# A change to a kernel

A Trainium2 kernel in raw Bass. Each change is traced through the code before it is run; then its result is given, and at the end why.

## The inputs

From the reference program:

~~~python
D_MODEL = 1024
BATCH = 1
SEQ = 512
DEPTH = 1
CHUNK = 64
GMLP_BLOCK = 128
GMLP_GROUPS = 8
GMLP_WIDTH = D_MODEL
GMLP_GROUP_WIDTH = GMLP_WIDTH // GMLP_GROUPS
HEAD_DIM = 64
N_HEADS = D_MODEL // HEAD_DIM
N_KV_HEADS = 4
WINDOW = 128
WINDOW_CHUNKS = WINDOW // CHUNK
ATTN_WIDTH = N_HEADS * HEAD_DIM
KV_WIDTH = N_KV_HEADS * HEAD_DIM
IN_SPLITS = (GMLP_WIDTH, GMLP_WIDTH, ATTN_WIDTH, KV_WIDTH, KV_WIDTH, D_MODEL, D_MODEL)
IN_WIDTH = sum(IN_SPLITS)
N_GROUPS = 4
EXPERTS_PER_GROUP = 8
N_EXPERTS = N_GROUPS * EXPERTS_PER_GROUP
TOP_K = 2
D_EXPERT = D_MODEL // 2
EPS = 1e-6
NEG_INF = -1e30
kernel_name = "hybrid_gmlp_swa_hmoe_block"
_drawn_inputs = setup_inputs
def setup_inputs(seed: int = 0) -> dict:
    key = jax.random.key(seed)
    ks = jax.random.split(key, 24)
    f32 = jnp.float32
    L = DEPTH
    def nrm(k, shape, scale):
        return jax.random.normal(k, shape, f32) * scale
    return {
        "x": nrm(ks[0], (BATCH, SEQ, D_MODEL), 1.0),
        "norm_mix_g": 1.0 + nrm(ks[1], (L, D_MODEL), 0.02),
        "w_in": nrm(ks[2], (L, D_MODEL, IN_WIDTH), D_MODEL ** -0.5),
        "gate_bias": nrm(ks[3], (L, 2 * D_MODEL), 0.1),
        "gmlp_ln_g": 1.0 + nrm(ks[4], (L, GMLP_WIDTH), 0.02),
        "gmlp_ln_b": nrm(ks[5], (L, GMLP_WIDTH), 0.02),
        "gmlp_w_s": nrm(ks[6], (L, GMLP_GROUPS, GMLP_BLOCK, GMLP_BLOCK), 0.5 * GMLP_BLOCK ** -0.5),
        "gmlp_b_s": 1.0 + nrm(ks[7], (L, GMLP_GROUPS, GMLP_BLOCK), 0.1),
        "attn_sinks": nrm(ks[8], (L, N_HEADS), 0.5),
        "w_branch_a": nrm(ks[9], (L, GMLP_WIDTH, D_MODEL), GMLP_WIDTH ** -0.5),
        "w_branch_b": nrm(ks[10], (L, ATTN_WIDTH, D_MODEL), ATTN_WIDTH ** -0.5),
        "w_out": nrm(ks[11], (L, D_MODEL, D_MODEL), D_MODEL ** -0.5),
        "norm_ffn_g": 1.0 + nrm(ks[12], (L, D_MODEL), 0.02),
        "w_router_group": nrm(ks[13], (L, D_MODEL, N_GROUPS), D_MODEL ** -0.5),
        "b_router_group": nrm(ks[14], (L, N_GROUPS), 0.01),
        "w_router_expert": nrm(ks[15], (L, D_MODEL, N_EXPERTS), D_MODEL ** -0.5),
        "b_router_expert": nrm(ks[16], (L, N_EXPERTS), 0.01),
        "w_gate": nrm(ks[17], (L, N_EXPERTS, D_MODEL, D_EXPERT), D_MODEL ** -0.5),
        "w_up": nrm(ks[18], (L, N_EXPERTS, D_MODEL, D_EXPERT), D_MODEL ** -0.5),
        "w_down": nrm(ks[19], (L, N_EXPERTS, D_EXPERT, D_MODEL), D_EXPERT ** -0.5),
        "norm_final_g": 1.0 + nrm(ks[20], (D_MODEL,), 0.02),
    }
def setup_inputs(seed=0):
    import zlib
    import numpy as np
    out = dict(_drawn_inputs(seed))
    spreads = {}
    factors = {'gmlp_ln_g': 3.913,
     'gmlp_ln_b': 4.912,
     'attn_sinks': 3.509,
     'b_router_group': 4.166,
     'b_router_expert': 3.314,
     'norm_final_g': 2.95}
    for name, (base, spread) in spreads.items():
        noise = np.random.default_rng([zlib.crc32(name.encode()), seed]).standard_normal(out[name].shape)
        drawn = base * np.exp(spread * noise) if base else spread * noise
        out[name] = __import__('jax').numpy.asarray(drawn.astype(out[name].dtype))
    for name, factor in factors.items():
        out[name] = (out[name] * factor).astype(out[name].dtype)
    return out
~~~

## The kernel

This version passes the check below. Parts that the changes do not touch are left out, as marked.

~~~python
from collections import namedtuple
from contextlib import ExitStack
import numpy as np
import concourse.bass as bass
from concourse import mybir
F32 = mybir.dt.float32
F32R = mybir.dt.float32r
BF16 = mybir.dt.bfloat16
I32 = mybir.dt.int32
ALU = mybir.AluOpType
ACT = mybir.ActivationFunctionType
AX = mybir.AxisListType
P = 128
# ... lines 14 to 17 left out
def build_block(nc, x, norm_mix_g, w_in, gate_bias, gmlp_ln_g, gmlp_ln_b, gmlp_w_s, gmlp_b_s,
# ... lines 19 to 21 left out
    _, SEQ, D = x.shape
    TT = SEQ // P
    KT = D // P
    GROUPS = gmlp_w_s.shape[1]
    H = attn_sinks.shape[1]
    KVW = (w_in.shape[2] - 5 * D) // 2
    HD = D // H
    KVH = KVW // HD
    REP = H // KVH
    CHUNKS = SEQ // HD
    NG = w_router_group.shape[2]
    NE = w_router_expert.shape[2]
    EPG = NE // NG
    DE = w_gate.shape[3]
# ... lines 36 to 43 left out
    FIXED = 4
# ... lines 45 to 55 left out
    OVER_AT = FIXED // 2 + 1
# ... lines 57 to 62 left out
    base = -(-nc.sbuf_base // 64) * 64
    def at(name, shape, dt, kb):
        return nc.alloc_sbuf_tensor_at(name, shape, dt, offset=base + int(kb * KB))
# ... lines 66 to 97 left out
    gbuf = [at(f"gbuf{b}", [P, SEQ], F32, 214 + 2 * b) for b in range(2)]
    vec_rows = at("vec_rows", [5 * KT, P], F32, 214)
    ident = at("ident", [P, P], F32, 218)
    small = at("small", [P, 220], F32, 218.5)
    R = [at(f"R{u}", [P, 8 * DE], F32, kb) for u, kb in enumerate((0, 32, 48, 64, 16, 80, 144, 160))]
# ... lines 103 to 113 stand in the diff
    ffn_g = at("ffn_g", [P, D], F32, 192)
# ... lines 115 to 118 left out
    onehot = at("onehot", [P, TT, 2 * P], F32R, 192)
# ... lines 120 to 126 left out
    row_iota = at("row_iota", [P, 2 * P], F32, 213)
# ... lines 128 to 137 left out
    mean_sq, rstd, root_work = col(TT), col(TT), col(TT)
# ... lines 139 to 142 left out
    row_first, row_second = row_both[:, 0:TT], row_both[:, TT:2 * TT]
# ... lines 144 to 152 left out
    sel, cand = (temp(f"route_p{i}", [P, 2, TT, NE]) for i in range(2))
    picked = at("picked", [P, TT, NE], BF16, 205)
    spaced_iota = at("spaced_iota", [P, 2 * P], F32, 204)
# ... lines 156 to 162 left out
    earlier = at("earlier", [P, P], BF16, 199)
# ... lines 164 to 168 left out
    ov_expert = at("ov_expert", [1, OV_TILES], I32, 199.75)
# ... lines 170 to 175 stand in the diff
        by_side = ctx.enter_context(nc.psum_tensor("by_side", [P, 2, 512], F32))
        high_banks = [ctx.enter_context(nc.psum_tensor(f"bank{i}", [P, 512], F32)) for i in range(5, 8)]
        bank = low_banks + [by_side[:, side, :] for side in range(2)] + high_banks
        def sem(name):
            return ctx.enter_context(nc.semaphore(name))
        WIDE, TALL = 4, 8
# ... lines 182 to 234 left out
        ident_made, iota_made, route_iotas_made = sem("ident_made"), sem("iota_made"), sem("route_iotas_made")
# ... lines 236 to 250 left out
        pv_done, att_ready, merged_ready, h_ready = (
            sem(n) for n in ("pv_done", "att_ready", "merged_ready", "h_ready"))
# ... lines 253 to 255 left out
        hn_hi_ready, hn_lo_ready = sem("hn_hi_ready"), sem("hn_lo_ready")
# ... lines 257 to 263 left out
        Line = namedtuple("Line", "row_step onehot_ready pack_done pack_a pack_b gate_done up_done silu_ready rows_ready "
                          "rows_turned actT_ready y_left down_done y_hi_ready y_lo_ready weights_turned "
                          "row_weight_ready onehotT_ready spread_done h_added")
        main = Line(*(sem(name) for name in Line._fields))
        over = Line(*(sem("over_" + name) for name in Line._fields))
        ysq_summed, y_gained, out_stored = sem("ysq_summed"), sem("y_gained"), sem("out_stored")
        final_g_psum, final_g_ready = sem("final_g_psum"), sem("final_g_ready")
# ... lines 271 to 277 stand in the diff
        gate_half_done, up_half_done, down_half_done = (sem(f"{name}_half_done") for name in ("gate", "up", "down"))
        last_loaded = [sem(f"last_loaded{c}") for c in range(4)]
        def wait_unit_used(eng, c):
# ... lines 281 to 292 left out
            elif c % 2 == 0:
                eng.wait_ge(half_used, 3 + (c - WO) // 2)
# ... lines 295 to 300 stand in the diff
            return 4 if i in QUAD_ROUNDS else 2
# ... lines 302 to 305 left out
        FINAL_TOKENS = ((0, 1), (1, 2), (2, 4))
# ... lines 307 to 309 left out
        def slots_of(i, m):
            ks = [step_at[i, m, a] for a in range(experts_of(i) // 2)]
            return [(k % 4, sum(PARTED.get(q, 32) for q in range(k % 4, k + 1, 4))) for k in ks]
# ... lines 313 to 319 left out
        def _(sp):
# ... lines 321 to 360 left out
            for c in range(2, UNITS - 2):
                load_unit(c)
                if c == GB + 3:
                    sp.wait_ge(att_ready, STEPS)
                    sp.dma_start(h_tok[:, :, :], x[0].rearrange("(t p) d -> p t d", p=P)).then_inc(x_reloaded, 16)
                    for dst, src in ((ffn_g[:, :], norm_ffn_g[0].partition_broadcast(P)),
                                     (w_router[:, :, 0:NG], w_router_group[0].rearrange("(c p) n -> p c n", p=P)),
                                     (w_router[:, :, NG:NR], w_router_expert[0].rearrange("(c p) n -> p c n", p=P)),
# ... lines 369 to 374 stand in the diff
            sp.dma_start(R[0][:, 0:4 * DE], flat(w_up, 2)[:, 0:4 * DE]).then_inc(spare_loaded, 16)
# ... lines 376 to 382 left out
            sp.dma_start(R[1][:, 6 * DE:8 * DE], flat(w_up, 3)[:, 6 * DE:8 * DE]).then_inc(spare_loaded, 16)
# ... lines 384 to 392 stand in the diff
                n_over = sp.value_load(ov_count[0:1, 0:1], min_val=0, max_val=OV_TILES)
# ... lines 394 to 470 left out
        def _(pool):
# ... lines 472 to 481 left out
            pool.iota(first_row[:, :], pattern=[[ROWS, NE]], base=0, channel_multiplier=0,
                      allow_small_or_imprecise_dtypes=True).then_inc(route_iotas_made, 1)
            pool.iota(ov_iota[:, :], pattern=[[1, NE]], base=0, channel_multiplier=0,
                      allow_small_or_imprecise_dtypes=True).then_inc(route_iotas_made, 1)
            pool.iota(spaced_iota[:, :], pattern=[[int(SPACED), FIXED], [1, ROWS]], base=0, channel_multiplier=0,
                      allow_small_or_imprecise_dtypes=True).then_inc(route_iotas_made, 1)
            pool.iota(spaced_row[:, :], pattern=[[int(SPACED) // P, NE]], base=0, channel_multiplier=0,
                      allow_small_or_imprecise_dtypes=True).then_inc(route_iotas_made, 1)
            pool.memset(all_ones[:, :], 1.0).then_inc(route_iotas_made, 1)
            turns = place_at.rearrange("q (b j) -> q b j", b=RUNS)
            pool.iota(turns[:, :, 0:4], pattern=[[4, RUNS], [1, 4]], base=HEAVY, channel_multiplier=0,
                      allow_small_or_imprecise_dtypes=True).then_inc(route_iotas_made, 1)
            pool.iota(turns[:, :, 4:], pattern=[[HEAVY_RUN, RUNS], [1, HEAVY_RUN]], base=0, channel_multiplier=0,
                      allow_small_or_imprecise_dtypes=True).then_inc(route_iotas_made, 1)
# ... lines 496 to 501 stand in the diff
                for _ in range(n):
                    pe.matmul(bank[3][:, 0:P], ident[:, :], ident[:, :], start=True, stop=True)
# ... lines 504 to 719 left out
            def keep_warm(n):
# ... lines 721 to 727 stand in the diff
                dst = bank[5][:, t * NE:(t + 1) * NE]
                pe.matmul(dst, all_ones[:, :], spaced_row[:, :], start=True, stop=False)
                for tp in range(t + 1):
                    mm = pe.matmul(dst, earlier[:, :] if tp == t else all_ones[:, :],
                                   picked[:, tp, :], start=False, stop=(tp == t))
            mm.then_inc(ranks_done, 1)
# ... lines 734 to 765 stand in the diff
                    for t in range(TT):
                        for part in (hn_hi, hn_lo):
                            mm = pe.matmul(bank[PACK_BANKS[c // 2]][:, (c % 2) * 2 * P:(c % 2 + 1) * 2 * P],
                                           part[:, t, c, :], onehot[:, t, :],
# ... lines 770 to 788 stand in the diff
                w = P // n_e
                for c in range(KT):
                    if gathered is not None and c % 4 == 0:
                        pe.wait_ge(line.pack_b if c else line.pack_a, gathered)
# ... lines 793 to 799 stand in the diff
                        mm.then_inc(half_done, 1)
                mm.then_inc(done, 1)
# ... lines 802 to 814 left out
            def project_down(line, slots, i, added, half_done=None):
                pe.wait_ge(line.actT_ready, i + 1)
                for slot, loaded in slots:
                    pe.wait_ge((slot_loaded if line is main else over_slot_loaded)[slot], loaded)
                n_e = 2 * len(slots)
                w = P // n_e
                dones = line.y_left, line.down_done
                if half_done is not None:
                    if i == 0:
                        pe.wait_ge(spare_loaded, 48)
                    else:
                        pe.wait_ge(line.h_added, added + 1)
                    for c in range(FT):
                        for n in range(2):
                            for s in range(n_e):
                                w_s = R[2 * slots[s // 2][0] + s % 2][:, c * D:(c + 1) * D]
                                if i == s == 0:
                                    w_s = first_down[c // 2][:, c % 2 * D:(c % 2 + 1) * D]
                                mm = pe.matmul(bank[5 + n][s * w:(s + 1) * w, :], actT[:, c, s * w:(s + 1) * w],
                                               w_s[:, n * 512:(n + 1) * 512],
                                               start=(c == 0), stop=(c == FT - 1))
                            if c == FT - 1:
                                mm.then_inc(dones[n], 1)
                        if c == FT // 2 - 1:
                            mm.then_inc(half_done, 1)
                    return
                for n, done in enumerate(dones):
                    if added is not None:
                        pe.wait_ge(line.h_added, added + n)
                    for c in range(FT):
                        for s in range(n_e):
                            mm = pe.matmul(bank[5 + n][s * w:(s + 1) * w, :], actT[:, c, s * w:(s + 1) * w],
                                           R[2 * slots[s // 2][0] + s % 2][:, c * D + n * 512:c * D + (n + 1) * 512],
                                           start=(c == 0), stop=(c == FT - 1))
                    mm.then_inc(done, 1)
# ... lines 850 to 861 left out
            def spread(line, i, n, odd):
# ... lines 863 to 865 left out
                for t in range(TT):
                    if n == 1 and t == TT - 1:
                        pe.wait_ge(line.h_added, 8 * i + 1)
                    dst = bank[SPREAD_BANKS[n][t]][:, :]
# ... lines 870 to 878 left out
            def low_final(j):
                n, t, b = FINAL[j]
                pe.matmul(bank[b][:, :], onehotT[LAST % 2][:, t * P:(t + 1) * P], y_lo[:, n * 512:(n + 1) * 512],
# ... lines 882 to 895 stand in the diff
                        spread(main, i - 1, n, 1 - odd)
                    pe.wait_ge(main.h_added, 8 * i)
                    with pe.If(n_over > 0):
                        with pe.Fori(0, OV_PAIRS // 4) as j:
                            for q in range(4):
# ... lines 901 to 910 left out
                                pe.wait_ge(over.h_added, 8 * o + 8)
                        gather_rows(over, OV_PAIRS // 2 + 1)
                        pe.wait_ge(over.pack_a, OV_PAIRS + 2)
# ... lines 914 to 928 stand in the diff
                if i in (0, OVER_AT):
                    fill(256)
                if i not in (0, OVER_AT):
                    pe.wait_ge(main.onehotT_ready, i + 1)
# ... lines 933 to 951 stand in the diff
            pe.wait_ge(main.h_added, 8 * (last - 1))
            project(main, slots_of(last, 0), odd, bank[0], main.gate_done, packed=None if odd else last + 1)
# ... lines 954 to 996 left out
        def _(act):
# ... lines 998 to 1122 left out
            def copy_hgT(t, half):
                act.wait_ge(hgT_psum, t + 1)
                act.activation(hgT[t // 2][:, 4 * half:4 * half + 4, (t % 2) * P:(t % 2 + 1) * P],
                               bank[4 + 2 * (t % 2) + half][:, :].rearrange("p (c q) -> p c q", c=4),
                               ACT.Copy).then_inc(hgT_c if half else hgT_a, 1)
# ... lines 1128 to 1130 left out
            square_h(1, 1)
# ... lines 1132 to 1138 stand in the diff
            scale_h(0)
# ... lines 1140 to 1148 left out
            act.wait_ge(route_sub, 2)
# ... lines 1150 to 1179 stand in the diff
                act.activation(actT[:, :, :], bank[4][:, :].rearrange("p (c q) -> p c q", c=FT),
                               ACT.Copy).then_inc(line.actT_ready, 1)
            def high_y(line, i, odd, n):
                act.wait_ge((line.y_left, line.down_done)[n], i + 1)
                act.activation(y_hi[:, n * 512:(n + 1) * 512], bank[5 + n][:, :], ACT.Copy,
                               scale=row_weight[odd]).then_inc(line.y_hi_ready, 1)
            def turn_and_scale(line, i, odd):
                copy_actT(line, i)
                scale_rows(line, i, odd)
            def scale_rows(line, i, odd):
# ... lines 1190 to 1197 stand in the diff
                    with act.If(n_over > 0):
                        with act.Fori(0, OV_PAIRS // 2) as g:
                            copy_pack(over, g)
# ... lines 1201 to 1212 stand in the diff
            for n in range(2):
                act.activation(final_g[:, n * 512:(n + 1) * 512], bank[1 + 3 * n][:, :], ACT.Copy).then_inc(final_g_ready, 1)
            act.activation(x_root[:, 0:1], eps_col, ACT.Sqrt)
            copy_actT(main, LAST)
# ... lines 1217 to 1250 left out
        def _(dve):
            steps = [0]
            def then(instruction):
                instruction.then_inc(dve_step, 1)
                steps[0] += 1
                dve.wait_ge(dve_step, steps[0])
# ... lines 1257 to 1503 left out
            copy_hgT(2)
# ... lines 1505 to 1515 stand in the diff
                return a[:, 0:n].unsqueeze(1).to_broadcast([P, TT, n])
# ... lines 1517 to 1522 left out
            dve.wait_ge(route_iotas_made, 10)
# ... lines 1524 to 1557 left out
            rows_of = row_both.rearrange("p (k t) -> p k t", k=2)
            def pick_rows(values):
# ... lines 1560 to 1592 stand in the diff
                then(dve.tensor_reduce(p_group, gexp[:, :, :], AX.X, ALU.add))
# ... lines 1594 to 1600 stand in the diff
                dve.tensor_copy(count[:, :], bank[6][:, 0:NE]).then_inc(ranks_read, 1)
                dve.wait_ge(ranks_read, 1)
            def make_weights(line, numbers, made):
                for t in range(TT):
                    dve.tensor_scalar(weight_a[:, t, :], numbers[:, :], row_first[:, t:t + 1], w_first[:, t:t + 1],
                                      ALU.is_equal, ALU.mult).then_inc(line.row_step, 1)
                    if t:
                        dve.wait_ge(line.row_step, made + 3 * t)
                    dve.tensor_scalar(weight_b[:, :], numbers[:, :], row_second[:, t:t + 1], w_second[:, t:t + 1],
                                      ALU.is_equal, ALU.mult).then_inc(line.row_step, 1)
                    dve.wait_ge(line.row_step, made + 3 * t + 2)
                    dve.tensor_tensor(weight_a[:, t, :], weight_a[:, t, :], weight_b[:, :], ALU.add).then_inc(line.row_step, 1)
                dve.wait_ge(line.row_step, made + 12)
            def make_onehot(line, g, made):
                make_weights(line, row_iota, made)
                dve.tensor_scalar(onehot[:, :, :], weight_a[:, :, :], 0.0, None, ALU.is_gt).then_inc(line.onehot_ready, 1)
                dve.tensor_scalar(row_both, row_both, -2.0 * P, None, ALU.add).then_inc(line.row_step, 1)
# ... lines 1618 to 1625 stand in the diff
                then(dve.scalar_tensor_tensor(out=delta[:, :], in0=count[:, :], scalar=float(NE), in1=expert_iota[:, :],
                                              op0=ALU.mult, op1=ALU.add))
                then(dve.tensor_tensor(sort_cmp[:, :, :], delta[:, rest].unsqueeze(1).to_broadcast([P, SORTED, SORTED]),
                                       delta[:, rest].unsqueeze(2).to_broadcast([P, SORTED, SORTED]), ALU.is_gt))
# ... lines 1630 to 1637 left out
            def final_rows():
# ... lines 1639 to 1662 left out
                src, dst, shift = scan_a, scan_b, 1
                while shift < NE:
                    dve.tensor_copy(dst[:, 0:shift], src[:, 0:shift])
                    then(dve.tensor_tensor(dst[:, shift:], src[:, shift:], src[:, 0:NE - shift], ALU.add))
                    src, dst, shift = dst, src, 2 * shift
# ... lines 1668 to 1670 left out
                then(dve.tensor_tensor(delta[:, :], delta[:, :], base_row[:, :], ALU.subtract))
                then(dve.tensor_tensor(delta[:, :], delta[:, :], cap[:, :], ALU.subtract))
                then(dve.tensor_tensor(beyond[:, :, :], beyond[:, :, :], wide_e(delta), ALU.mult))
# ... lines 1674 to 1679 stand in the diff
# ... lines 1680 to 1682 left out
            def row_weights(line, i, odd):
                dve.wait_ge(line.weights_turned, i + 1)
                dve.tensor_reduce(row_weight[odd], bank[7][:, :], AX.X, ALU.add).then_inc(line.row_weight_ready, 1)
# ... lines 1686 to 1692 left out
            def low_y(line, i, odd, halves=(0, 1)):
                dve.wait_ge(line.row_weight_ready, i + 1)
                for n in halves:
                    dve.wait_ge(line.y_hi_ready, 2 * i + n + 1)
                    dve.scalar_tensor_tensor(out=y_lo[:, n * 512:(n + 1) * 512], in0=bank[5 + n][:, :], scalar=row_weight[odd],
                                             in1=y_hi[:, n * 512:(n + 1) * 512].bitcast(F32), op0=ALU.mult,
                                             op1=ALU.subtract).then_inc(line.y_lo_ready, 1)
            def add_rows(line, i):
                for n in range(2):
                    for t in range(TT):
# ... lines 1703 to 1716 stand in the diff
                    sort_experts()
                if i == OVER_AT:
                    n_over = dve.value_load(ov_count[0:1, 0:1], min_val=0, max_val=OV_TILES)
                    dve.wait_ge(main.h_added, 8 * (i - 1))
                    add_rows(main, i - 1)
                    dve.wait_ge(main.h_added, 8 * i)
                    with dve.If(n_over > 0):
# ... lines 1724 to 1726 left out
                        with dve.Fori(0, OV_PAIRS // 2) as g:
                            make_onehot(over, g + 1, 13 * g + 1)
                            copy_pack(over, g)
                            for odd in range(2):
# ... lines 1731 to 1735 left out
                                dve.wait_ge(over.h_added, 8 * o + 8)
                                dve.memset(root_work, 0.0).then_inc(over_pair_free, 1)
                        dve.tensor_scalar(row_both, row_both, AHEAD + 2 * P * (1 + OV_PAIRS // 2), None, ALU.add).then_inc(over.row_step, 1)
                        dve.wait_ge(over.row_step, 13 * (OV_PAIRS // 2) + 2)
# ... lines 1740 to 1759 stand in the diff
            add_rows(main, LAST - 1)
            dve.wait_ge(main.h_added, 8 * LAST)
# ... lines 1762 to 1768 left out
            def final_mean(group):
                t0, t1 = FINAL_TOKENS[group]
                part = slice(t0, t1)
# ... lines 1772 to 1817 left out
        args.append(nc.dram_tensor(name, a.shape, mybir.dt.from_np(a.dtype), kind="ExternalInput").ap())
# ... lines 1819 to 1823 left out
~~~

## The check

Each version is built for the chip and then run in the instruction-level simulator with its race detector on. The run must end, and the outputs must be finite and agree with the reference within bounds. A version can fail by a data race, a semaphore race, a deadlock, NaN or inf, wrong values, a read of memory that it has not written, or a refusal by the build. The simulator fills memory that was never written with NaN and refuses most reads of bytes that still belong to an earlier tile.

## Change 1, to the kernel above

~~~diff
--- before.py
+++ after.py
@@ -103,11 +103,13 @@
     first_gate = at("first_gate", [P, 8 * DE], F32, 8)
     gate_rest = at("gate_rest", [P, 2 * DE], F32, 200)
     first_down = [at(f"first_down{half}", [P, 4 * DE], F32, kb) for half, kb in enumerate((24, 136))]
-    hn_hi = at("hn_hi", [P, TT, KT, P], F32R, 96)
-    hn_lo = at("hn_lo", [P, TT, KT, P], F32R, 112)
+    hn = at("hn", [P, TT, KT, P], F32, 96)
+    hn_lo = at("hn_lo", [P, TT, KT, P], F32R, 96)
+    hn_hi = at("hn_hi", [P, TT, KT, P], F32R, 112)
     hg = at("hg", [P, TT, KT, P], F32, 128)
     hgT = [at(f"hgT{j}", [P, KT, 2 * P], F32, 144 + 8 * j) for j in range(2)]
-    packT = at("packT", [P, KT, 2 * P], F32, 128)
+    packT = at("packT", [P, 2, KT, P], F32, 128)
+    rows = at("rows", [P, KT * P], F32, 132)
     y_hi = at("y_hi", [P, D], F32R, 136)
     y_lo = at("y_lo", [P, D], F32R, 140)
     h_tok = at("h_tok", [P, TT, D], F32, 176)
@@ -170,6 +172,9 @@
     ov_count = at("ov_count", [1, 1], I32, 199.8125)
     order = at("order", [1, NE], I32, 199.875)
     place_at = at("place_at", [1, RUNS * (4 + HEAVY_RUN)], F32, 219.375)
+    token_number = at("token_number", [P, TT], F32, 219.625)
+    row_token = at("row_token", [P, 3], I32, 219.6875)
+    hn_rows = nc.dram_tensor("hn_rows", [SEQ + 1, D], F32, kind="Internal").ap()
     ctx = ExitStack()
     with ctx:
         low_banks = [ctx.enter_context(nc.psum_tensor(f"bank{i}", [P, 512], F32)) for i in range(3)]
@@ -271,7 +276,9 @@
         y_mean_ready, y_root_ready = sem("y_mean_ready"), sem("y_root_ready")
         y_rstd_ready, last_spread = sem("y_rstd_ready"), sem("last_spread")
         result_low, result_high = sem("result_low"), sem("result_high")
-        ranks_read, first_onehot, first_weights = sem("ranks_read"), sem("first_onehot"), sem("first_weights")
+        ranks_read, first_weights = sem("ranks_read"), sem("first_weights")
+        hn_ready, hn_stored, mask_step, masks_ready = (sem(n) for n in ("hn_ready", "hn_stored", "mask_step", "masks_ready"))
+        tokens_summed, row_token_ready, rows_landed = (sem(n) for n in ("tokens_summed", "row_token_ready", "rows_landed"))
         rows_left, rows_right, left_turned, right_turned = (
             sem(n) for n in ("rows_left", "rows_right", "left_turned", "right_turned"))
         ordered, spare_loaded = sem("ordered"), sem("spare_loaded")
@@ -295,6 +302,8 @@
             else:
                 eng.wait_ge(dve_tile_done, 16 + 4 * ((c - WO) // 2 + 1))
         PACK_BANKS = (2, 3, 7, 4)
+        def packs_done(line, g):
+            return 4 * g - 6 if line is main else 4 * g
         SPREAD_BANKS = ((2, 3, 5, 6), (7, 0, 1, 2))
         FINAL = ((0, 0, 2), (0, 1, 3), (0, 2, 0), (0, 3, 1), (1, 0, 7), (1, 1, 4), (1, 2, 5), (1, 3, 6))
         def experts_of(i):
@@ -369,6 +378,8 @@
                                      (b_router[:, 0:NG], b_router_group[0].partition_broadcast(P)),
                                      (b_router[:, NG:NR], b_router_expert[0].partition_broadcast(P))):
                         sp.dma_start(dst, src).then_inc(late_loaded, 16)
+            sp.wait_ge(ident_made, 2)
+            sp.dma_start(hn_rows[0:1, :].rearrange("o (a n) -> (o a) n", n=HD), ident[HD:HD + D // HD, 0:HD]).then_inc(hn_stored, 16)
             wait_unit_used(sp, WO - 2)
             sp.dma_start(first_gate[:, :], flat(w_gate, 0)).then_inc(slot_loaded[0], 16)
             sp.dma_start(first_down[0][:, :], flat(w_down, 0)[:, 0:4 * DE]).then_inc(slot_loaded[2], 16)
@@ -384,9 +395,11 @@
             sp.dma_start(R[5][:, :], flat(w_down, 1)).then_inc(slot_loaded[2], 16)
             sp.wait_ge(dve_tile_done, 24)
             sp.dma_start(R[7][:, :], flat(w_gate, 3)).then_inc(slot_loaded[3], 16)
+            for t in range(TT):
+                sp.wait_ge(hn_ready, t + 1)
+                sp.dma_start(hn_rows[1 + t * P:1 + (t + 1) * P, :], hn[:, t, :, :].rearrange("p c q -> p (c q)")).then_inc(hn_stored, 16)
             sp.wait_ge(logits_done, TT)
             sp.dma_start(R[6][:, :], flat(w_gate, 2)).then_inc(slot_loaded[3], 16)
-            sp.wait_ge(hn_lo_ready, TT)
             sp.dma_start(first_down[1][:, :], flat(w_down, 0)[:, 4 * DE:8 * DE]).then_inc(spare_loaded, 16)
             def load_overflow():
                 sp.wait_ge(routed, 1)
@@ -496,6 +509,19 @@
             pool.wait_ge(route_iotas_made, 9)
             pool.affine_select(out=earlier[:, :], in_=all_ones[:, :], compare_op=ALU.is_gt, fill=0.0, base=0,
                                pattern=[[1, P]], channel_multiplier=-1).then_inc(route_iotas_made, 1)
+            pool.iota(token_number[:, :], pattern=[[P, TT]], base=1, channel_multiplier=1,
+                      allow_small_or_imprecise_dtypes=True).then_inc(route_iotas_made, 1)
+            def fetch_rows(r):
+                if r:
+                    pool.wait_ge(left_turned, r)
+                    pool.wait_ge(right_turned, r)
+                pool.wait_ge(row_token_ready, r + 1)
+                pool.indirect_dma_start(out=rows[:, :], out_offset=None, in_=hn_rows[:, :],
+                                        in_offset=bass.IndirectOffsetOnAxis(ap=row_token[:, r:r + 1], axis=0)
+                                        ).then_inc(rows_landed, 16)
+            pool.wait_ge(hn_stored, 16 * (TT + 1))
+            for r in range(3):
+                fetch_rows(r)
         @block.tensor
         def _(pe):
             def idle_products(n):
@@ -721,7 +747,7 @@
                 for _ in range(n):
                     pe.matmul(bank[4][:, :], ident[:, :], h_tok[:, 0, 0:512], start=True, stop=True)
             keep_warm(5)
-            pe.wait_ge(route_iotas_made, 10)
+            pe.wait_ge(route_iotas_made, 11)
             pe.wait_ge(picked_ready, 1)
             pe.wait_ge(h_ready, 2 * TT)
             for t in range(TT):
@@ -734,32 +760,17 @@
             for t in range(TT):
                 mm = pe.matmul(bank[6][:, 0:NE], all_ones[:, :], picked[:, t, :], start=(t == 0), stop=(t == TT - 1))
             mm.then_inc(ranks_done, 1)
-            def gather_first():
-                def add_part(part, t, c):
-                    last = part is hn_lo and t == TT - 1
-                    mm = pe.matmul(bank[PACK_BANKS[c // 2]][:, (c % 2) * 2 * P:(c % 2 + 1) * 2 * P],
-                                   part[:, t, c, :], onehot[:, t, :], start=(part is hn_hi and t == 0 and c % 2 == 0),
-                                   stop=last, skip_group_check=True)
-                    if last and c % 2 == 1:
-                        mm.then_inc(main.pack_done, 1)
-                def add_high(t):
-                    pe.wait_ge(first_onehot, t + 1)
-                    pe.wait_ge(hn_hi_ready, t + 1)
-                    for c in range(KT):
-                        add_part(hn_hi, t, c)
-                def add_low(t):
-                    pe.wait_ge(hn_lo_ready, t + 1)
-                    for c in range(KT):
-                        add_part(hn_lo, t, c)
-                add_high(0)
-                add_low(0)
-                for t in range(1, TT):
-                    add_high(t)
-                add_low(1)
-                pe.wait_ge(hn_lo_ready, TT)
-                for c in range(KT):
-                    for t in (2, 3):
-                        add_part(hn_lo, t, c)
+            def number_rows(r, b):
+                pe.wait_ge(masks_ready, TT * (r + 1))
+                for t in range(TT):
+                    mm = pe.matmul(bank[b][:, 0:1], onehot[:, t, r % 2 * P:(r % 2 + 1) * P].bitcast(F32), token_number[:, t:t + 1],
+                                   start=(t == 0), stop=(t == TT - 1))
+                mm.then_inc(tokens_summed, 1)
+            def turn_fetched(r, n, b):
+                pe.wait_ge(rows_landed, 16 * (r + 1))
+                for c in range(4 * n, 4 * n + 4):
+                    mm = pe.transpose(bank[b][:, c % 4 * P:(c % 4 + 1) * P], rows[:, c * P:(c + 1) * P], ident[:, :])
+                mm.then_inc((left_turned, right_turned)[n], 1)
             def gather_rows(line, g):
                 pe.wait_ge(line.onehot_ready, g)
                 for c in range(KT):
@@ -770,19 +781,19 @@
                                            start=(t == 0 and part is hn_hi), stop=(t == TT - 1 and part is hn_lo))
                     if c % 2 == 1:
                         mm.then_inc(line.pack_done, 1)
-            def gather_half(r, n):
+            def gather_half(n):
                 for part in (hn_hi, hn_lo):
                     for t in range(TT):
-                        mm = pe.matmul(bank[2 + n][:, :], onehot[:, t, r * P:(r + 1) * P],
+                        mm = pe.matmul(bank[2 + n][:, :], onehot[:, t, P:2 * P],
                                        part[:, t, 4 * n:4 * n + 4, :].rearrange("p c q -> p (c q)"),
                                        start=(part is hn_hi and t == 0), stop=(part is hn_lo and t == TT - 1))
                 mm.then_inc(main.pack_done, 1)
-            def turn_gathered(r, n):
-                pe.wait_ge((rows_left, rows_right)[n], r + 1)
+            def turn_gathered(n):
+                pe.wait_ge((rows_left, rows_right)[n], 1)
                 for c in range(4 * n, 4 * n + 4):
-                    mm = pe.transpose(bank[2 + n][:, c % 4 * P:(c % 4 + 1) * P], packT[:, c, r * P:(r + 1) * P], ident[:, :])
+                    mm = pe.transpose(bank[2 + n][:, c % 4 * P:(c % 4 + 1) * P], rows[:, c * P:(c + 1) * P], ident[:, :])
                 mm.then_inc((left_turned, right_turned)[n], 1)
-            def project(line, slots, odd, dst, done, packed=None, half_done=None, part_of=None, gathered=None):
+            def project(line, slots, side, dst, done, packed=None, half_done=None, part_of=None, gathered=None):
                 for slot, loaded in slots:
                     pe.wait_ge((slot_loaded if line is main else over_slot_loaded)[slot], loaded)
                 n_e = 2 * len(slots)
@@ -793,7 +804,7 @@
                     if packed is not None and c % 2 == 0:
                         pe.wait_ge(line.pack_b if c // 2 % 2 else line.pack_a, packed + c // 4)
                     for s in range(n_e):
-                        mm = pe.matmul(dst[s * w:(s + 1) * w, :], packT[:, c, odd * P + s * w:odd * P + (s + 1) * w],
+                        mm = pe.matmul(dst[s * w:(s + 1) * w, :], packT[:, side, c, s * w:(s + 1) * w],
                                        part_of(s, c) if part_of else R[2 * slots[s // 2][0] + s % 2][:, c * DE:(c + 1) * DE],
                                        start=(c == 0), stop=(c == KT - 1))
                     if half_done is not None and (c == KT // 2 - 1 or half_done is up_half_done and c == KT // 4 - 1):
@@ -882,14 +893,17 @@
                           start=False, stop=True).then_inc(last_spread, 1)
             def fill(n, b=3):
                 pe.matmul(bank[b][:, 0:n], ident[:, :], h_tok[:, 0, 0:n], start=True, stop=True)
-            keep_warm(1)
-            gather_first()
+            number_rows(0, 0)
+            keep_warm(2)
+            number_rows(1, 1)
+            keep_warm(2)
+            for n in range(2):
+                turn_fetched(0, n, 2 + n)
             for i in range(LAST):
                 odd = i % 2
+                side = odd if i > 2 else 0
                 if i == OVER_AT:
                     n_over = pe.value_load(ov_count[0:1, 0:1], min_val=0, max_val=OV_TILES)
-                    for n in range(2):
-                        turn_gathered(1, n)
                     pe.wait_ge(main.pack_a, 4)
                     pe.wait_ge(main.pack_b, 4)
                     for n in range(2):
@@ -914,15 +928,22 @@
                         pe.wait_ge(over.pack_b, OV_PAIRS + 2)
                 elif i >= 2:
                     pe.wait_ge(main.h_added, 8 * (i - 1))
-                project(main, slots_of(i, 0), odd, bank[0], main.gate_done, packed=None if odd or i == 2 else i + 1,
+                project(main, slots_of(i, 0), side, bank[0], main.gate_done, packed=None if odd or i < 4 else i + 1,
                         half_done=gate_half_done if i < 3 else None, part_of=None if i else first_gate_part,
-                        gathered=3 if i == 2 else None)
+                        gathered=i + 1 if i < 4 else None)
                 if i == 0:
                     pe.wait_ge(first_weights, 1)
                 turn_weights(main, odd)
-                project(main, slots_of(i, 1), odd, bank[1], main.up_done, half_done=None if i else up_half_done)
+                if i == 1:
+                    number_rows(2, 2)
+                project(main, slots_of(i, 1), side, bank[1], main.up_done, half_done=None if i else up_half_done)
+                if i == 1:
+                    pe.wait_ge(row_token_ready, 3)
                 if i not in (0, OVER_AT):
                     spread(main, i - 1, 0, 1 - odd)
+                elif i == 0:
+                    for n in range(2):
+                        turn_fetched(1, n, 2 + n)
                 else:
                     fill(512)
                 turn_rows(main, i)
@@ -933,19 +954,21 @@
                     spread(main, i - 1, 1, 1 - odd)
                 if i == 0:
                     pe.wait_ge(ranks_read, 1)
+                if i == 1:
+                    pe.wait_ge(main.h_added, 2)
+                    turn_fetched(2, 0, 3)
+                    pe.wait_ge(main.actT_ready, 2)
+                    turn_fetched(2, 1, 4)
+                project_down(main, slots_of(i, 2), i, 8 * (i - 1) + 3 if i else None, None if i > 1 else down_half_done)
                 if i == 2:
                     pe.wait_ge(main.h_added, 8 * i)
+                    pe.wait_ge(main.onehot_ready, 1)
+                    pe.wait_ge(hn_lo_ready, TT)
                     for n in range(2):
-                        gather_half(1, n)
-                project_down(main, slots_of(i, 2), i, 8 * (i - 1) + 3 if i else None, None if i > 1 else down_half_done)
-                if i == 1:
-                    pe.wait_ge(main.h_added, 8 * i)
-                    pe.wait_ge(main.onehot_ready, 1)
+                        gather_half(n)
                     for n in range(2):
-                        gather_half(0, n)
-                    for n in range(2):
-                        turn_gathered(0, n)
-                elif odd:
+                        turn_gathered(n)
+                elif odd and i > 1:
                     pe.wait_ge(main.h_added, 8 * i)
                     gather_rows(main, i // 2 + 1)
             last, odd = LAST, LAST % 2
@@ -1132,7 +1155,9 @@
             def scale_h(t):
                 act.wait_ge(rstd_ready, t // 2 + 1)
                 act.wait_ge(hg_ready, TT + t + 1)
-                act.activation(hn_hi[:, t, :, :], hg[:, t, :, :], ACT.Copy, scale=rstd[:, t:t + 1]).then_inc(hn_hi_ready, 1)
+                act.activation(hn[:, t, :, :], hg[:, t, :, :], ACT.Copy, scale=rstd[:, t:t + 1]).then_inc(hn_ready, 1)
+            def high_h(t):
+                act.activation(hn_hi[:, t, :, :], hn[:, t, :, :], ACT.Copy).then_inc(hn_hi_ready, 1)
             copy_hgT(0, 0)
             copy_hgT(1, 0)
             square_h(1, 2)
@@ -1150,30 +1175,24 @@
             act.activation(r4[5], r4[5], ACT.Exp).then_inc(route_exp, 1)
             def copy_pack(line, g):
                 for c in (0, 4):
-                    act.wait_ge(line.pack_done, 4 * g + c // 2 + 1)
-                    act.activation(packT[:, c:c + 2, :], bank[PACK_BANKS[c // 2]][:, :].rearrange("p (c q) -> p c q", c=2),
+                    act.wait_ge(line.pack_done, packs_done(line, g) + c // 2 + 1)
+                    act.activation(packT[:, :, c:c + 2, :].rearrange("p o c q -> p c o q"),
+                                   bank[PACK_BANKS[c // 2]][:, :].rearrange("p (c o q) -> p c o q", c=2, o=2),
                                    ACT.Copy).then_inc(line.pack_a, 1)
-            def copy_rows(r, n):
-                act.wait_ge(main.pack_done, 4 + 2 * r + n + 1)
-                act.activation(packT[:, 4 * n:4 * n + 4, r * P:(r + 1) * P],
-                               bank[2 + n][:, :].rearrange("q (c p) -> q c p", c=4),
-                               ACT.Copy).then_inc((rows_left, rows_right)[n], 1)
-            def copy_turned(r, n):
+            def copy_rows(n):
+                act.wait_ge(main.pack_done, n + 1)
+                act.activation(rows[:, n * 512:(n + 1) * 512], bank[2 + n][:, :], ACT.Copy).then_inc((rows_left, rows_right)[n], 1)
+            def copy_turned(r, n, b):
                 act.wait_ge((left_turned, right_turned)[n], r + 1)
-                act.activation(packT[:, 4 * n:4 * n + 4, r * P:(r + 1) * P],
-                               bank[2 + n][:, :].rearrange("p (c q) -> p c q", c=4),
+                if 0 < r < 3:
+                    act.wait_ge(main.up_done, r)
+                act.activation(packT[:, r // 3, 4 * n:4 * n + 4, :], bank[b][:, :].rearrange("p (c q) -> p c q", c=4),
                                ACT.Copy).then_inc((main.pack_a, main.pack_b)[n], 1)
-            def expert_pair(line, i, odd, gathered=False):
+            def silu_rows(line, i):
                 act.wait_ge(line.gate_done, i + 1)
                 act.activation(silu_g[:, :], bank[0][:, :], ACT.Silu).then_inc(line.silu_ready, 1)
-                if gathered:
-                    copy_actT(line, i)
-                    for n in range(2):
-                        copy_rows(1, n)
-                    scale_rows(line, i, odd)
-                    for n in range(2):
-                        copy_turned(1, n)
-                    return
+            def expert_pair(line, i, odd):
+                silu_rows(line, i)
                 turn_and_scale(line, i, odd)
             def copy_actT(line, i):
                 act.wait_ge(line.rows_turned, i + 1)
@@ -1190,8 +1209,7 @@
                 act.wait_ge(line.row_weight_ready, i + 1)
                 for n in range(2):
                     high_y(line, i, odd, n)
-            act.wait_ge(h_ready, 8)
-            copy_pack(main, 0)
+            copy_turned(0, 0, 2)
             for i in range(LAST):
                 if i == OVER_AT:
                     n_over = act.value_load(ov_count[0:1, 0:1], min_val=0, max_val=OV_TILES)
@@ -1201,12 +1219,30 @@
                             for odd in range(2):
                                 expert_pair(over, 2 * g + odd, odd)
                         copy_pack(over, OV_PAIRS // 2)
-                expert_pair(main, i, i % 2, i == 2)
+                if i > 2:
+                    expert_pair(main, i, i % 2)
+                    if i % 2:
+                        copy_pack(main, i // 2 + 1)
+                    continue
+                silu_rows(main, i)
+                if i == 0:
+                    copy_turned(1, 0, 2)
+                if i == 2:
+                    act.wait_ge(main.up_done, 3)
+                    high_h(0)
+                    high_h(1)
+                copy_actT(main, i)
                 if i == 1:
-                    copy_rows(0, 0)
-                    copy_turned(0, 0)
-                elif i % 2:
-                    copy_pack(main, i // 2 + 1)
+                    copy_turned(2, 0, 3)
+                if i == 2:
+                    high_h(2)
+                    high_h(3)
+                scale_rows(main, i, i % 2)
+                if i == 2:
+                    for n in range(2):
+                        copy_rows(n)
+                    for n in range(2):
+                        copy_turned(3, n, 2 + n)
             act.wait_ge(main.gate_done, LAST + 1)
             act.activation(silu_g[:, :], bank[0][:, :], ACT.Silu).then_inc(main.silu_ready, 1)
             act.wait_ge(final_g_psum, 1)
@@ -1505,11 +1541,8 @@
             norm_h(1)
             def low_h(t):
                 dve.wait_ge(hn_hi_ready, t + 1)
-                dve.scalar_tensor_tensor(out=hn_lo[:, t, :, :], in0=hg[:, t, :, :], scalar=rstd[:, t:t + 1],
-                                         in1=hn_hi[:, t, :, :].bitcast(F32), op0=ALU.mult,
-                                         op1=ALU.subtract).then_inc(hn_lo_ready, 1)
-            low_h(0)
-            low_h(1)
+                dve.tensor_tensor(hn_lo[:, t, :, :], hn[:, t, :, :], hn_hi[:, t, :, :].bitcast(F32),
+                                  ALU.subtract).then_inc(hn_lo_ready, 1)
             def wide_t(a, n):
                 return a.unsqueeze(2).to_broadcast([P, TT, n])
             def wide_e(a, n=NE):
@@ -1560,33 +1593,27 @@
                 then(dve.tensor_tensor(cand[:, :, :, :], sel[:, :, :, :],
                                        values.unsqueeze(1).to_broadcast([P, 2, TT, NE]), ALU.mult))
                 then(dve.tensor_reduce(rows_of, cand[:, :, :, :], AX.X, ALU.add))
-            def pick_rows_of(values, t0, t1):
-                then(dve.tensor_tensor(cand[:, :, t0:t1, :], sel[:, :, t0:t1, :],
-                                       values[:, t0:t1, :].unsqueeze(1).to_broadcast([P, 2, t1 - t0, NE]), ALU.mult))
-                then(dve.tensor_reduce(rows_of[:, :, t0:t1], cand[:, :, t0:t1, :], AX.X, ALU.add))
             dve.wait_ge(choices_spread, 2)
             dve.wait_ge(ranks_done, 1)
             ranks = bank[5][:, 0:TT * NE].rearrange("p (t e) -> p t e", t=TT)
-            def first_rows(t):
-                dve.tensor_scalar(onehot[:, t, :], spaced_iota[:, :], row_first[:, t:t + 1], None,
-                                  ALU.is_equal).then_inc(main.row_step, 1)
-            def second_rows(t):
-                dve.wait_ge(main.row_step, t + 1)
-                dve.scalar_tensor_tensor(out=onehot[:, t, :], in0=spaced_iota[:, :], scalar=row_second[:, t:t + 1],
-                                         in1=onehot[:, t, :].bitcast(F32), op0=ALU.is_equal,
-                                         op1=ALU.add).then_inc(first_onehot, 1)
-            pick_rows_of(ranks, 0, 1)
-            first_rows(0)
-            second_rows(0)
-            pick_rows_of(ranks, 1, TT)
-            first_rows(1)
-            first_rows(2)
-            second_rows(1)
-            first_rows(3)
-            second_rows(2)
-            second_rows(3)
-            for t in range(2, TT):
-                low_h(t)
+            def mask_rows(r, numbers):
+                cols = slice(r % 2 * P, (r % 2 + 1) * P)
+                for t in range(TT):
+                    dve.tensor_scalar(onehot[:, t, cols], numbers[:, cols], row_first[:, t:t + 1], None,
+                                      ALU.is_equal).then_inc(mask_step, 1)
+                for t in range(TT):
+                    dve.wait_ge(mask_step, TT * r + t + 1)
+                    dve.scalar_tensor_tensor(out=onehot[:, t, cols], in0=numbers[:, cols], scalar=row_second[:, t:t + 1],
+                                             in1=onehot[:, t, cols].bitcast(F32), op0=ALU.is_equal,
+                                             op1=ALU.add).then_inc(masks_ready, 1)
+            def number_rows(r, b):
+                dve.wait_ge(tokens_summed, r + 1)
+                dve.tensor_copy(row_token[:, r:r + 1], bank[b][:, 0:1]).then_inc(row_token_ready, 1)
+            pick_rows(ranks)
+            mask_rows(0, spaced_iota)
+            number_rows(0, 0)
+            mask_rows(1, spaced_iota)
+            number_rows(1, 1)
             def first_group_weights():
                 dve.wait_ge(route_exp, 2)
                 dve.tensor_scalar(v1, gap, 1.0, None, ALU.add)
@@ -1594,7 +1621,7 @@
                 then(dve.tensor_tensor(v1, v1, p_group, ALU.mult))
                 then(dve.reciprocal(w_first, v1))
                 then(dve.tensor_tensor(w_second, gap, w_first, ALU.mult))
-                make_weights(main, spaced_iota, 4)
+                make_weights(main, spaced_iota, 0)
                 dve.memset(root_work, 0.0).then_inc(first_weights, 1)
                 then(dve.tensor_copy(rank[:, :, :], ranks))
                 dve.wait_ge(ranks_done, 2)
@@ -1618,8 +1645,9 @@
                 dve.wait_ge(line.row_step, made + 13)
             def copy_pack(line, g):
                 for c in (2, 6):
-                    dve.wait_ge(line.pack_done, 4 * g + c // 2 + 1)
-                    dve.tensor_copy(packT[:, c:c + 2, :], bank[PACK_BANKS[c // 2]][:, :].rearrange("p (c q) -> p c q", c=2)
+                    dve.wait_ge(line.pack_done, packs_done(line, g) + c // 2 + 1)
+                    dve.tensor_copy(packT[:, :, c:c + 2, :].rearrange("p o c q -> p c o q"),
+                                    bank[PACK_BANKS[c // 2]][:, :].rearrange("p (c o q) -> p c o q", c=2, o=2)
                                     ).then_inc(line.pack_b, 1)
             def sort_experts():
                 rest = slice(FIXED, NE)
@@ -1674,6 +1702,7 @@
                 then(dve.tensor_tensor(em[:, :, :], rank[:, :, :], wide_e(base_row), ALU.add))
                 then(dve.tensor_tensor(em[:, :, :], em[:, :, :], beyond[:, :, :], ALU.add))
                 pick_rows(em[:, :, :])
+                mask_rows(2, row_iota)
                 then(dve.tensor_tensor(ov_cmp[:, :, :], sums[0:1, :].unsqueeze(1).to_broadcast([1, OV_TILES, NE]),
                                        ov_iota[:, 0:OV_TILES].unsqueeze(2).to_broadcast([1, OV_TILES, NE]), ALU.is_le))
                 then(dve.tensor_reduce(ov_id[:, 0:OV_TILES], ov_cmp[:, :, :], AX.X, ALU.add))
@@ -1703,14 +1732,13 @@
                         dve.wait_ge(line.spread_done, 8 * i + TT * n + t + 1)
                         part = h_tok[:, t, n * 512:(n + 1) * 512]
                         dve.tensor_tensor(part, bank[SPREAD_BANKS[n][t]][:, :], part, ALU.add).then_inc(line.h_added, 1)
-            def copy_right_rows():
-                dve.wait_ge(main.pack_done, 6)
-                dve.tensor_copy(packT[:, 4:8, 0:P], bank[3][:, :].rearrange("q (c p) -> q c p", c=4)).then_inc(rows_right, 1)
-            def copy_right_turned():
-                dve.wait_ge(right_turned, 1)
-                dve.tensor_copy(packT[:, 4:8, 0:P], bank[3][:, :].rearrange("p (c q) -> p c q", c=4)).then_inc(main.pack_b, 1)
+            def copy_right(r, b):
+                dve.wait_ge(right_turned, r + 1)
+                if r:
+                    dve.wait_ge(main.up_done, r)
+                dve.tensor_copy(packT[:, 0, 4:8, :], bank[b][:, :].rearrange("p (c q) -> p c q", c=4)).then_inc(main.pack_b, 1)
             AHEAD = 2.0 * P * (GATHERS - OVER_AT // 2 - 1)
-            copy_pack(main, 0)
+            copy_right(0, 3)
             for i in range(LAST):
                 if i == 0:
                     first_group_weights()
@@ -1740,20 +1768,26 @@
                         make_onehot(over, OV_PAIRS // 2 + 1, 13 * (OV_PAIRS // 2) + 2)
                         copy_pack(over, OV_PAIRS // 2)
                 row_weights(main, i, i % 2)
+                if i == 1:
+                    number_rows(2, 2)
                 if i % 2:
-                    make_onehot(main, i // 2 + 1, 13 * (i // 2 + 1) + 3)
+                    make_onehot(main, i // 2 + 1, 13 * (i // 2 + 1) - 1)
                 act_on_rows(main, i)
                 if i == 0:
+                    copy_right(1, 3)
                     final_rows()
                 elif i != OVER_AT:
                     if i > 1:
                         dve.wait_ge(main.h_added, 8 * (i - 1))
                     add_rows(main, i - 1)
+                if i == 1:
+                    copy_right(2, 4)
+                if i == 2:
+                    dve.wait_ge(hn_stored, 16 * (TT + 1))
+                    for t in range(TT):
+                        low_h(t)
                 low_y(main, i, i % 2)
-                if i == 1:
-                    copy_right_rows()
-                    copy_right_turned()
-                elif i % 2:
+                if i % 2 and i > 1:
                     copy_pack(main, i // 2 + 1)
             row_weights(main, LAST, LAST % 2)
             dve.wait_ge(main.h_added, 8 * (LAST - 1))
~~~

### Trace

1. Hunks in order.
- Layout: `hn` F32 at 96, `hn_lo` moved to 96, `hn_hi` to 112, `packT` becomes [P,2,KT,P] at 128, `rows` at 132.
- New `token_number`, `row_token` and DRAM `hn_rows`.
- Semaphores: `first_onehot` goes; `hn_ready`, `hn_stored`, `mask_step`, `masks_ready`, `tokens_summed`, `row_token_ready` and `rows_landed` come.
- `packs_done` offset.
- SP: zero row and four stores of `hn`; the `hn_lo_ready` wait goes.
- Pool: one more iota, the eleventh increment of `route_iotas_made`, and three indirect fetches.
- PE: `gather_first` removed; `number_rows` and `turn_fetched` added (banks 0 to 4); `gather_half` reduced; loop over i changed.
- ACT: `scale_h`, `high_h`, `copy_turned`, `silu_rows`, new loop.
- DVE: `low_h`, `mask_rows`, `number_rows`, `copy_right`, `row_step` constants.

2. Aliases. Can `rows` (132 to 136) land on live `hg` (128 to 144)? Pool waits `hn_stored` 16*5 = 80, which needs all four `hn_ready`, so `scale_h` has read all of `hg`; `low_h` now reads `hn`. `first_down[1]` at 136 follows the same four waits on SP. Closed.

3. Token numbers. `token_number` is 1 + p + 128t, matching `hn_rows[1 + t*P ...]`. An empty row sums to 0 and fetches row 0. That row comes from `ident[64:80, 0:64]`, off the diagonal, so it holds zeros. `mask_rows` is self-counted: r = 0 waits `mask_step` 1..4, r = 1 waits 5..8, r = 2 waits 9..12. PE waits `masks_ready` 4, 8, 12. The counts agree.

4. `hn_lo` over `hn`. DVE waits `hn_stored` 80, then `hn_hi_ready` t+1 for each t, so both the store and `high_h(t)` have read `hn[:, t]`. The subtraction is in place with the same pattern. Closed.

5. Counts. Main `row_step`: 12 after the first weights; `make_onehot(main, 1, 12)` ends at 25; at i = 3 made = 25. For `pack_done`, the two halves give 2, and gather 2 gives 3..6 against 4*2-6 = 2 plus 1..4. `pack_a` is 1, 2, 3, 4 for r = 0..3, then 5 and 6 against `packed` 5 and 6 at i = 4. `pack_b` likewise: three from `copy_right`, one from ACT.

6. Fetch r+1 overwriting `rows`. Pool waits `left_turned` and `right_turned` at r+1, so the PE reads are over. For r = 3, `copy_turned(3, 0)` writes `packT[:, 1, 0:4]`, which is `rows[:, 0:512]`, after `left_turned` 4; the right transposes read the other half.

7. Banks 0 and 1. Does up(0) overwrite bank 1 before DVE reads it for r = 1? `project` waits `pack_b` 1 at c = 4 of the gate. DVE raises that in `copy_right(0, 3)`, after its `number_rows(1, 1)`. Closed. Bank 0 is covered through `row_token_ready`, `rows_landed` and the transposes.

8. Banks 2 and 3 at i = 0 on PE. Gate(0), weights and up(0) are issued, then the new branch `elif i == 0: for n in range(2): turn_fetched(1, n, 2 + n)`. Bank 3 now holds c = 4..7 of fetched row block 1, and `right_turned` reaches 2. Next is `turn_rows(main, 0)`. Then come the unchanged lines `if i in (0, OVER_AT): fill(256)`, with `def fill(n, b=3)`. That is a matmul into `bank[3][:, 0:256]` with `start=True`. Bank 3 is `by_side[:, 0, :]`, the same object the transposes wrote.

9. Is the DVE read of bank 3 finished by then? On DVE at i = 0 the order is `act_on_rows(main, 0)`, then `copy_right(1, 3)`, which waits `right_turned` 2 and `up_done` 1 and reads all 512 columns of `bank[3]`. It raises `pack_b` to 2. PE waits for `pack_b` 2 only in gate(1), in the next trip. Between `turn_fetched(1, 1, 3)` and `fill(256)` stands only `turn_rows`, whose body is left out. It serves both lines and depends on the rows DVE makes in `act_on_rows`, which precedes the copy. `pe.wait_ge(ranks_read, 1)` comes after the fill and concerns another event. No printed wait therefore puts the fill behind the copy.

10. Before the change, bank 3 at this point held nothing live: `fill(512)` and `fill(256)` both landed there after the packs had been copied. The change replaced the first filler but left the second. The transposed columns 0:256 (c = 4 and 5) may be overwritten by ident times `h_tok`, and PE writing while VectorE reads one bank and quadrant is the collision the Trainium skill describes in "PSUM — Partial Sum Buffer". The fill becomes ready when the DVE products have been turned, close to the moment DVE starts the copy.

11. Other bank reuse. At i = 1, `turn_fetched(2, 0, 3)` waits `h_added` 2, the add that read bank 3; bank 4 waits `actT_ready` 2; bank 2 for `number_rows(2, 2)` is protected by `pack_a` 2 before and `row_token_ready` 3 after. At i = 2, `gather_half` waits `h_added` 16. At i = 3 the fills come after the `pack_a` and `pack_b` 4 waits. All are closed.

12. Deadlock at i = 1. DVE waits `tokens_summed` 3, which PE raises before up(1) from masks made in `final_rows` at i = 0, so no cycle forms. The indirect fetch depends on descriptor space set in left-out lines, which the printed code does not settle.

13. Weighing. The counts and the aliases hold. The unordered pair is PE `fill(256)` at i = 0 writing `bank[3][:, 0:256]` against DVE `copy_right(1, 3)` reading it. It exists on every schedule. The race detector is expected to report it before any output is compared; wrong values would be its consequence.

Verdict before the run: it fails with a data race (chance of passing: 5 in 100).

### Result

The version failed with a data race.

~~~text
PsumBankConflict: PSUM bank conflict (core 0): DVE READ(by_side) and the earlier PE WRITE(by_side) both use PSUM bank 3, partitions 0-31, and nothing orders them: the earlier instruction is PE instruction #2122 and engine DVE is only synchronized with PE instructions through #2117.
Prior Instruction I-3574 :  PE Matmult out=[dt.float32@by_side_set:[[1024, 128], [1, 256]]] in=[dt.float32@h_tok_113_set:[[4096, 128], [1, 256]], dt.float32@ident_89_set:[[128, 128], [1, 128]]] start_tensor_calc=True stop_tensor_calc=True tile_size=(128, 128) tile_position=(0, 0) 
Current Instruction I-7534 : DVE TensorCopy wait:S[up_done]>=1 out=[dt.float32@packT_109_set+512:[[2048, 128], [1, 512]]] in=[dt.float32@by_side_set:[[1024, 128], [1, 512]]]  update:S[pack_b]++1
~~~

## Trying a fix

Steps 8 to 10 and 13 found this. The message's DVE READ is `copy_right(1, 3)` (I-7534, `up_done` 1, 512 columns of `by_side`). Its PE WRITE #2122 (I-3574) is the 256-column `fill(256)` at i = 0. DVE is synchronized only through PE #2117. The filler must avoid bank 3 there.

~~~diff
--- before.py
+++ after.py
@@ -948,5 +948,5 @@
                     fill(512)
                 turn_rows(main, i)
-                if i in (0, OVER_AT):
+                if i == OVER_AT:
                     fill(256)
                 if i not in (0, OVER_AT):
~~~

Without that filler, the next printed write to bank 3 is the spread at i = 1, after gate(1) has waited for `pack_b` 2, which `copy_right(1, 3)` raises. The filler feeds no result and raises no semaphore, so no count moves. At `OVER_AT` the fills remain behind the `pack_a` and `pack_b` 4 waits. The remaining risk is a later fault that this one hid, in the blocks for r = 2 and 3 or in left-out lines. Chance of passing: 72 in 100.

The patched version passed the check.

The run confirms that nothing else stops the simulator check; the patched version was not run on a chip. The patch cures the fault by removing the write, and gives up only the filler between `turn_rows` and the `ranks_read` wait at i = 0. "The filler must avoid bank 3 there" is too strong: a wait for `pack_b` 2 before `fill(256)` would also order the pair.

## Why change 1 failed

The rule comes from the Trainium skill on PSUM: a TensorE write and a VectorE read may not meet in one bank and quadrant, so scratch products count as writes too. Before the change, gate(0) waited on `pack_a` and `pack_b`, which rise once the packs have been copied out, so both fillers of trip 0 found nothing live in bank 3. On a chip the meeting raises an error and spoils reads, and a fill that finished first would replace columns 0:256.

The trace in hindsight. The forecast was right. Step 8 decided it by following `fill(n, b=3)` after the new transposes into bank 3, and step 9 by listing the copy's waits; both hold. Step 9 rested partly on the left-out bodies of `turn_rows` and `act_on_rows`; the message settles that they do not order this pair. The passing patched version bears out step 12's finding of no deadlock and settles its doubt about the indirect fetch, for the simulator only.

To carry over. When a change puts live data into a PSUM bank that warm-up or filler matmuls use as scratch, check every filler that TensorE still issues after the new write and before it waits for the reader on the other engine, default bank arguments included.
